# A change to a kernel

A Trainium2 kernel in raw Bass. Each change is traced through the code before it is run; then its result is given, and at the end why.

## The inputs

From the reference program:

~~~python
D_MODEL = 1024
BATCH = 1
SEQ = 512
DEPTH = 2
ATTN_HEADS = 8
ATTN_HEAD_DIM = 64
ATTN_WIDTH = ATTN_HEADS * ATTN_HEAD_DIM
IDX_HEADS = 4
IDX_HEAD_DIM = 64
MAX_TOPK = 256
Q_BLOCK = 128
HGRN_HEADS = 4
HGRN_KEY_DIM = 128
HGRN_VAL_DIM = 128
HGRN_F_WIDTH = HGRN_HEADS * HGRN_KEY_DIM
HGRN_WIDTH = HGRN_HEADS * HGRN_VAL_DIM
HGRN_CHUNK = 64
D_FF = -(-8 * D_MODEL // (3 * 256)) * 256
ROPE_THETA = 10000.0
EPS = 1e-6
IN_WIDTHS = (ATTN_WIDTH, ATTN_WIDTH, ATTN_WIDTH,
             IDX_HEADS * IDX_HEAD_DIM, IDX_HEAD_DIM, IDX_HEADS,
             HGRN_F_WIDTH, HGRN_F_WIDTH, HGRN_WIDTH, HGRN_WIDTH,
             D_MODEL, D_MODEL)
D_IN = sum(IN_WIDTHS)
DEPTH_2 = 1
N_META = 16
GRID_W = 64
HEAD_DIM = 64
A_HEADS = 8
A_KV_HEADS = 2
A_GROUP = A_HEADS // A_KV_HEADS
A_WIDTH = A_HEADS * HEAD_DIM
A_KV_WIDTH = A_KV_HEADS * HEAD_DIM
B_HEADS = 4
B_VDIM = 2 * HEAD_DIM
B_WIDTH = B_HEADS * B_VDIM
MIX_WIDTH = A_WIDTH + B_WIDTH
_drawn_inputs = setup_inputs
def setup_inputs(seed=0):
    out = dict(first_inputs(seed))
    for name, value in second_inputs(seed + 1).items():
        if name != "x":
            out[name + "_2"] = value
    return out
def setup_inputs(seed=0):
    import zlib
    import numpy as np
    out = dict(_drawn_inputs(seed))
    spreads = {}
    factors = {'norm_mix': 4.128,
     'norm_ffn': 3.59,
     'q_norm': 8.0,
     'k_norm': 8.0,
     'hgrn_norm': 8.0,
     'hgrn_lower_bound': 4.838,
     'a_q_norm_g_2': 8.0,
     'a_k_norm_g_2': 8.0,
     'b_lambda_q2_2': 21.706,
     'b_lambda_k2_2': 64.0,
     'meta_tokens_2': 3.763,
     'b_q_norm_g_2': 8.0,
     'b_k_norm_g_2': 8.0,
     'b_lambda_q1_2': 5.399,
     'b_lambda_k1_2': 8.0,
     'b_subln_g_2': 8.0,
     'ffn_norm_g_2': 8.0}
    for name, (base, spread) in spreads.items():
        noise = np.random.default_rng([zlib.crc32(name.encode()), seed]).standard_normal(out[name].shape)
        drawn = base * np.exp(spread * noise) if base else spread * noise
        out[name] = __import__('jax').numpy.asarray(drawn.astype(out[name].dtype))
    for name, factor in factors.items():
        out[name] = (out[name] * factor).astype(out[name].dtype)
    return out
~~~

## The kernel

This version passes the check below. Parts that the changes do not touch are left out, as marked.

~~~python
from contextlib import ExitStack
import numpy as np
import concourse.bass as bass
from concourse import mybir
F32 = mybir.dt.float32
F32R = mybir.dt.float32r
I32 = mybir.dt.int32
ACT = mybir.ActivationFunctionType
ALU = mybir.AluOpType
AX = mybir.AxisListType
P = 128
D = 1024
T = 512
KT = D // P
TB = T // P
LAYERS = 2
# ... lines 17 to 22 left out
AH, AD = 8, 64
IH = 4
HH = 4
WSLOTS = 6
TURNS = 6
# ... lines 28 to 30 left out
NKEYS = [P * (b + 1) for b in range(TB)]
# ... lines 32 to 40 left out
V_W = 79
META = 16
TM = T + META
L2 = LAYERS
GRID = 64
# ... lines 46 to 66 left out
def weight_plan():
    chunks, tiles, ready, midway = [], [], {}, [0]
    def tile(name, bank, chunk_end=True):
# ... lines 70 to 108 left out
    for l in range(LAYERS + 1):
# ... lines 110 to 128 left out
    bank = dict(tiles)
    seq, before, last, used = {}, {}, {}, [0] * NB
    for n, b in tiles:
        before[n], last[b] = last.get(b), n
        seq[n] = used[b]
        used[b] += not counted_apart(n[1])
# ... lines 135 to 140 stand in the diff
PAIRS_A = 4
STEPS = TB * UNITS
LAG = 2
LAM_INIT = 0.8 - 0.6
# ... lines 145 to 151 left out
def program(nc, wst, xin, pos, cst, vec, cst2, meta, gates, out):
    chunks, index, ready, bankof, seq, before = weight_plan()
    ctx = ExitStack()
    with ctx:
        origin = -(-nc.sbuf_base // 32) * 32
        def sbt(name, kb, *dims, dt=F32):
            shape = [P, *dims]
            return nc.alloc_sbuf_tensor_at(name, shape, dt, offset=origin + int(kb * 1024))
        x_sb = sbt("x_sb", 0, KT, T)
        h_hi = sbt("h_hi", 16, KT, T, dt=F32R)
        h_lo = sbt("h_lo", 32, KT, T, dt=F32R)
# ... lines 163 to 165 left out
        cos_t, sin_t = sbt("cos_t", 96, T), sbt("sin_t", 98, T)
        rstd = sbt("rstd", 100, T)
        kc = sbt("kc", 102, C_W)
        vecs = sbt("vecs", 106.28125, V_W)
        small = sbt("small", 106.625, 128)
        WK = 107.25
# ... lines 172 to 175 left out
        v_sb = sbt("v_sb", WK + 40, 4, T)
        iqk = sbt("iqk", WK + 48, 3, T)
        score = sbt("score", WK + 54, 3, T)
        bias_t = sbt("bias_t", WK + 60, 1280)
# ... lines 180 to 187 stand in the diff
        b_sb = sbt("b_sb", WK + 32, 4, T)
        xl = [sbt("xl0", WK + 24, 4, T), sbt("xl1", WK + 56, 4, T)]
        hv_sb = sbt("hv_sb", WK + 40, 4, T)
        a_sb = sbt("a_sb", WK + 48, 4, T)
# ... lines 192 to 217 left out
        raw2 = [sbt(f"raw2{i}", WK + 51 + 2 * i, T) for i in range(TURNS)]
# ... lines 219 to 221 left out
        rot2 = [sbt(f"rot2{i}", WK + 75 + 2 * i, T) for i in range(TURNS)]
# ... lines 223 to 226 left out
        vmz = sbt("vmz", WK + 40.5, P)
        osq2, ors2 = sbt("osq2", WK, T), sbt("ors2", WK + 2, T)
        posi = sbt("posi", WK, T, dt=I32)
        ang, kk, rr, rc = (sbt(f"ang{i}", WK + 2 + 2 * i, T) for i in range(4))
# ... lines 231 to 236 stand in the diff
        ones, ident, block, causal = (kc[:, P * i:P * i + P] for i in range(4))
        inv = kc[:, C_INV:C_INV + 1]
        eps = small[:, 127:128]
        def sem(name):
            return ctx.enter_context(nc.semaphore(name))
# ... lines 242 to 245 left out
        w_used = sem("w_used")
        acc_ready = sem("acc_ready")
# ... lines 248 to 251 left out
        tab_done = sem("tab_done")
        x_new = sem("x_new")
        x_half = sem("x_half")
        sq_ready = sem("sq_ready")
        sum_done = sem("sum_done")
        ms_done = sem("ms_done")
        rstd_ready = sem("rstd_ready")
        ht_ready = sem("ht_ready")
# ... lines 260 to 265 stand in the diff
        rope_done = sem("rope_done")
        iwt_ready = sem("iwt_ready")
        is_ready = sem("is_ready")
        relu_ready = sem("relu_ready")
        relu_used = sem("relu_used")
# ... lines 271 to 290 left out
        cross_taken = sem("cross_taken")
# ... lines 292 to 307 left out
        ysp_lo = sem("ysp_lo")
# ... lines 309 to 368 left out
        def chain(eng, s):
            n = [0]
            def step(ins):
                n[0] += 1
                ins.then_inc(s, 1)
                return n[0]
            def after(k):
                eng.wait_ge(s, k)
            return step, after
        @blk.sync
        def _(eng):
# ... lines 380 to 387 left out
            with eng.Fori(1, rounds) as r:
                for s in range(WSLOTS):
                    eng.wait_ge(w_used, r * WSLOTS + (s + 1 - WSLOTS))
                    load(r * WSLOTS + s, s)
            for c in range(rounds * WSLOTS, len(chunks)):
                eng.wait_ge(w_used, c - WSLOTS + 1)
                load(c, c % WSLOTS)
            for i in range(KT):
                eng.wait_ge(x_new, 16 * LAYERS + KT + i + 1)
# ... lines 397 to 446 left out
        def _(eng):
            step, after = chain(eng, astep)
            eng.dma_start(kc[:, :], cst).then_inc(in_dma, 16)
            eng.dma_start(vecs[:, :], vec).then_inc(in_dma, 16)
            eng.dma_start(posi[:, :], pos.to_broadcast([P, T])).then_inc(pos_dma, 16)
            lbv = [small[:, 64 + 4 * i:68 + 4 * i] for i in range(8)]
            def tables():
                eng.wait_ge(tab_done, 1)
                eng.activation(lbv[1], lbv[1], ACT.Exp).then_inc(tab_done, 1)
                eng.activation(lbv[2], lbv[2], ACT.Exp).then_inc(tab_done, 1)
                eng.wait_ge(tab_done, 4)
                eng.activation(lbv[6], lbv[6], ACT.Ln).then_inc(tab_done, 1)
                eng.wait_ge(tab_done, 6)
                eng.activation(sin_t[:, :], rr[:, :], ACT.Sin).then_inc(tab_done, 1)
                eng.activation(cos_t[:, :], rc[:, :], ACT.Sin).then_inc(tab_done, 1)
# ... lines 462 to 465 left out
            def free(ins, name):
                ins.then_inc(acc_free[bankof[name]], 1)
            def square(n, j, half=None):
# ... lines 469 to 477 left out
                dst = sqb[j % 2] if j else ssum
                cols = slice(0, T) if half is None else HALVES[half]
                eng.activation(dst[:, cols], x_sb[:, j, cols], ACT.Square).then_inc(sq_ready, 1)
# ... lines 481 to 487 left out
            def normalise(n):
                square(n, 7, 0)
                for half, cols in enumerate(HALVES):
                    eng.wait_ge(ms_done, rstd_before(n) + half + 1)
                    after(step(eng.activation(rstd[:, cols], bank(6 + half, 0, HALF), ACT.Ln, scale=1.0 / D, bias=eps)))
                    eng.activation(rstd[:, cols], rstd[:, cols], ACT.Exp, scale=-0.5).then_inc(rstd_ready, 1)
                    for j in range(KT):
                        if half == 0 and j == 5:
                            square(n, 7, 1)
                        eng.wait_ge(ht_ready, 16 * (n // 2) + 8 * half + j + 1)
                        eng.activation(h_hi[:, j, cols], htb[j % 2][:, cols], ACT.Copy).then_inc(hi_ready, 1)
            def scaled_top(n, j):
                if n == 2 * L2 + 1:
                    eng.wait_ge(w_used, index[(L2, "wo7")] + 1)
# ... lines 502 to 504 left out
                eng.activation(h_hi[:, j, :], x_sb[:, j, :], ACT.Copy, scale=vecs[:, g:g + 1]).then_inc(hi_ready, 1)
            def norm_behind(n):
# ... lines 507 to 522 left out
                eng.activation(bank(6), rstd[:, :], ACT.Copy).then_inc(rstd_ready, 1)
            def exchange(g, src, w=T):
                dst = (rot if g < R0 else rot2)[g % TURNS]
                for odd in range(2):
                    eng.dma_start(dst[odd::2, 0:w], src[1 - odd::2, 0:w]).then_inc(rot_dma[g % TURNS], 16)
            def ffn(l):
                def tile(r, s):
# ... lines 530 to 532 left out
                    eng.activation(a_hi[:, bass.ds(r * 2 + s, 1), :].rearrange("p o t -> p (o t)"), ft[s][:, :], ACT.Copy)\
# ... lines 534 to 537 left out
            def head_norm_2(r):
                w = 5 * META if R2_NAMES[r] == "mk" else T
                eng.wait_ge(rms_ready, Q0 + r + 1)
                if r >= 2:
                    eng.wait_ge(rope_done, R0 + r - 1)
                after(step(eng.activation(rrs2[r % 2][:, 0:w], bank(6 + r % 2, 0, w), ACT.Ln, scale=1.0 / AD, bias=eps)))
                eng.activation(rrs2[r % 2][:, 0:w], rrs2[r % 2][:, 0:w], ACT.Exp, scale=-0.5).then_inc(rrs_ready, 1)
            for l in range(LAYERS):
# ... lines 546 to 551 stand in the diff
                        iw_rows = slice(AD, AD + IH)
                        eng.activation(iwt[iw_rows, :], a[iw_rows, :], ACT.Copy, scale=1.0 / 16).then_inc(iw_ready, 1)
                    free(eng.activation(raw[r % TURNS][:, :], a, ACT.Copy), (l, n))
                    taken(eng, (l, n))
                    exchange(11 * l + r, raw[r % TURNS])
                eng.wait_ge(rope_done, 11 * l + 1)
                eng.dma_start(iqk[AD:P, 0, :], iqk[0:AD, 0, :]).then_inc(ik_dma, 16)
                def qk_copy(i):
# ... lines 560 to 562 left out
                    if r >= TURNS:
                        eng.wait_ge(rope_done, 11 * l + r - TURNS + 1)
                    free(eng.activation(raw[r % TURNS][:, :], a, ACT.Copy), n)
                    taken(eng, n)
                    exchange(11 * l + r, raw[r % TURNS])
                def qk_square(i):
# ... lines 569 to 572 left out
                    eng.activation(rsq[i % 2][:, :], raw[r % TURNS][:, :], ACT.Square).then_inc(rsq_ready, 1)
                def qk_norm(i):
                    eng.wait_ge(rms_ready, 8 * l + i + 1)
                    dst = q_sb[:, i, :] if i < 4 else k_sb[:, i - 4, :]
                    after(step(eng.activation(dst, bank(6 + i % 2), ACT.Ln, scale=1.0 / AD, bias=eps)))
                    eng.activation(dst, dst, ACT.Exp, scale=-0.5).then_inc(rrs_ready, 1)
# ... lines 579 to 587 stand in the diff
                    if i + 3 < 8:
                        qk_copy(i + 3)
                    qk_square(i)
                    if i:
                        qk_norm(i - 1)
                qk_norm(7)
                for t in range(TB):
                    free(eng.activation(v_sb[:, t, :], acc((l, f"v{t}")), ACT.Copy), (l, f"v{t}"))
                for i in range(4):
                    free(eng.activation(f_sb[:, i, :], acc((l, f"f{i}")), ACT.Copy), (l, f"f{i}"))
                def results(p):
                    eng.wait_ge(y_ready, 4 * l + p + 1)
                    eng.activation(ya[:, p, :], bank(6), ACT.Copy).then_inc(y_taken, 1)
                def exps(p, lo, hi):
                    eng.wait_ge(negm_ready, 4 * l + p + 1)
                    for n in range(lo, hi):
                        b, i = n // 2, n % 2
                        x = p_sb[i][:, b, 0:NKEYS[b]]
                        eng.activation(x, x, ACT.Exp, scale=AD ** -0.5, bias=small[:, 8 + n:9 + n],
                                       accum_out=small[:, 32 + n:33 + n]).then_inc(p_exp, 1)
                def turned(p):
                    for b in range(TB):
# ... lines 610 to 612 left out
                        eng.activation(pt_sb[0][:, 0:b + 1, b * P:(b + 1) * P],
                                       bank(TURN_BANKS[b % 2][0], 0, NKEYS[b]).rearrange("p (k q) -> p k q", q=P),
                                       ACT.Copy).then_inc(t_taken[0], 1)
# ... lines 616 to 678 left out
                def split_y(i):
# ... lines 680 to 682 left out
                    eng.activation(h_hi[:, i, :], src, ACT.Copy).then_inc(ysp_hi, 1)
                for h in range(HH):
# ... lines 685 to 687 left out
                    eng.activation(cross[h % 2][:, :], bank(2 + 2 * (h % 2), 0, 768), ACT.Copy).then_inc(cross_taken, 1)
                    gate_step(9 + h)
                    if h == HH - 1:
                        eng.wait_ge(w_used, index[(l, "gate15")] + 1)
# ... lines 692 to 708 left out
                def fetch(i):
# ... lines 710 to 712 left out
                    elif i == 0:
                        eng.wait_ge(gate_out[0], 128 * (l + 1))
                        eng.wait_ge(gate_out[1], 128 * (l + 1))
                        eng.wait_ge(ysp_lo, 8 * (l + 1))
# ... lines 717 to 725 left out
                for i in range(KT):
# ... lines 727 to 729 left out
                    eng.activation(m_hi[:, i, :], mt[i % 2][:, :], ACT.Copy).then_inc(m_top, 1)
                    if i + 2 < KT:
                        fetch(i + 2)
                if l == LAYERS - 1:
                    eng.wait_ge(yh_ready, 4 * LAYERS)
# ... lines 735 to 748 left out
            for r in range(len(R2_NAMES)):
                n = (L2, R2_NAMES[r])
                w = 5 * META if n[1] == "mk" else T
                if n[1] == "mk":
                    acc(n)
                    eng.activation(kmt[0:META, :], ps[0:META, 3 * 512:3 * 512 + 5 * P], ACT.Copy).then_inc(kmt_ready, 1)
# ... lines 755 to 758 left out
                if r >= TURNS:
                    eng.wait_ge(rope_done, R0 + r - TURNS + 1)
# ... lines 761 to 765 left out
                eng.activation(rsq2[r % 2][:, 0:w], raw2[r % TURNS][:, 0:w], ACT.Square).then_inc(rsq_ready, 1)
# ... lines 767 to 771 left out
            eng.activation(vmz[0:META, 0:AD], acc((L2, "vam"))[0:META, 0:AD], ACT.Copy).then_inc(vz_ready, 1)
# ... lines 773 to 788 left out
            def turned(t):
# ... lines 790 to 796 left out
                eng.activation(pt2[0][:, :, b * P:(b + 1) * P], bank(4).rearrange("p (k q) -> p k q", q=P),
                               ACT.Copy).then_inc(t2_taken[0], 1)
            def turned_meta(u):
                rows = 2 * META if u < PAIRS_A else META
                eng.wait_ge(tm_ready, u + 1)
                eng.activation(ptm[0:rows, :], bank(6)[0:rows, :], ACT.Copy).then_inc(tm_taken, 1)
            def result(u):
                eng.wait_ge(y2_ready, u + 1)
                if u < PAIRS_A:
                    eng.activation(h_hi[:, u, :], bank(7), ACT.Copy).then_inc(ysp_hi, 1)
                    return
                h = u - PAIRS_A
                if h:
                    eng.wait_ge(ysp_lo, 8 * L2 + 4 + h)
                eng.activation(osb2[:, :], bank(7), ACT.Copy).then_inc(y2_taken, 1)
# ... lines 812 to 817 left out
            def result_split(h):
                eng.wait_ge(yb_ready, h + 1)
                eng.activation(h_hi[:, 4 + h, :], osb2[:, :], ACT.Copy).then_inc(ysp_hi, 1)
            eng.wait_ge(rope_done, R0 + len(R2_NAMES))
# ... lines 822 to 838 left out
        def _(eng):
# ... lines 840 to 849 left out
            def norm(n, between={}):
                g = V_NORM + 8 * n
                for half, cols in enumerate(HALVES):
                    eng.wait_ge(rstd_ready, rstd_before(n) + half + 1)
# ... lines 854 to 886 left out
            def tables():
# ... lines 888 to 891 left out
                eng.tensor_tensor(lbv[2], b1, lbv[0], ALU.subtract).then_inc(tab_done, 1)
                eng.wait_ge(tab_done, 3)
# ... lines 894 to 901 left out
                eng.tensor_scalar(lbv[6], lbv[3], 2.0 ** -60, None, ALU.max).then_inc(tab_done, 1)
                eng.wait_ge(tab_done, 5)
# ... lines 904 to 909 left out
                eng.tensor_scalar(rc[:, :], rc[:, :], float(np.pi), float(-np.pi), ALU.min, ALU.max).then_inc(tab_done, 1)
                eng.wait_ge(tab_done, 8)
            def add_square(n, j):
# ... lines 913 to 916 left out
                eng.tensor_tensor(ssum[:, :], ssum[:, :], sqb[j % 2][:, :], ALU.add).then_inc(sum_done, 1)
            def residual(l, kind, i, half=None):
                a = acc((l, f"{kind}{i}" + ("b" if half else "")))
                if half is None:
                    eng.tensor_tensor(x_sb[:, i, :], x_sb[:, i, :], a, ALU.add).then_inc(x_new, 1)
                else:
                    x = x_sb[:, i, HALVES[half]]
                    eng.tensor_tensor(x, x, a[:, 0:HALF], ALU.add).then_inc(x_new if half else x_half, 1)
# ... lines 925 to 944 left out
            def ffn(l):
                chunk0 = index[(l, "g0")]
                eng.wait_ge(rstd_ready, rstd_before(2 * l + 1) + 1)
                def tile(r, s):
                    b = bankof[(l, f"g{s}")]
                    eng.wait_ge(w_used, r * 4 + (chunk0 + 2 * s + 1))
# ... lines 951 to 953 left out
                    eng.wait_ge(w_used, r * 4 + (chunk0 + 2 * s + 2))
# ... lines 955 to 981 left out
            def rope_2(r):
                n = R2_NAMES[r]
                taken(eng, (L2, n))
                if r:
                    eng.wait_ge(rope_done, R0 + r)
# ... lines 987 to 998 left out
                eng.wait_ge(rot_dma[(R0 + r) % TURNS], 32 * ((R0 + r) // TURNS + 1))
# ... lines 1000 to 1006 left out
                if n == "mk":
                    v6 = lambda t: t[:, 0:5 * META].rearrange("p (k t) -> p k t", t=META)
                    ins = eng.tensor_tensor(kab[:, :, T:TM], v6(rt3), v6(rrs2[r % 2]), ALU.mult)
                elif n[0] == "k":
                    ins = eng.tensor_tensor(kab[:, int(n[2]) + (n[1] == "b"), 0:T], rt3[:, :], rrs2[r % 2][:, :],
                                            ALU.mult)
                else:
                    ins = eng.scalar_tensor_tensor(qab[:, int(n[2]) + 4 * (n[1] == "b"), :], rt3[:, :], AD ** -0.5,
                                                   rrs2[r % 2][:, :], ALU.mult, ALU.mult)
                ins.then_inc(rope_done, 1)
# ... lines 1017 to 1028 left out
            def difference(t):
# ... lines 1030 to 1034 left out
                eng.scalar_tensor_tensor(x[:, 2 * b, :], x[:, 2 * b, :], small[:, 32 + c:33 + c], x[:, 2 * b + 1, :],
                                         ALU.mult, ALU.add).then_inc(wb_ready, 1)
            def turned(t):
# ... lines 1038 to 1046 left out
            def result_lower(u):
                eng.wait_ge(ysp_hi, 8 * L2 + u + 1)
                eng.tensor_tensor(h_lo[:, u, :], bank(7) if u < PAIRS_A else osb2[:, :], h_hi[:, u, :].bitcast(F32),
                                  ALU.subtract).then_inc(ysp_lo, 1)
# ... lines 1051 to 1054 left out
            for l in range(LAYERS):
# ... lines 1056 to 1067 left out
                def rope(r):
                    i = r - 3
                    dst = iqk[:, r, :] if r < 3 else q_sb[:, i, :] if i < 4 else k_sb[:, i - 4, :]
                    name = (l, ("ik", "iq0", "iq1")[r] if r < 3 else f"q{i}" if i < 4 else f"k{i - 4}")
                    taken(eng, name)
                    if l or r:
# ... lines 1074 to 1098 stand in the diff
                eng.tensor_copy(small[:, 16:32], bank(6, 0, 16)).then_inc(iwt_ready, 1)
                eng.wait_ge(iwt_ready, 2 * l + 2)
                last = {}
                for u in range(12):
                    b, h = 1 + u // 4, u % 4
                    nk = NKEYS[b]
# ... lines 1105 to 1114 stand in the diff
                for b in (1, 2, 3):
                    dg = score[:, b - 1, b * P:(b + 1) * P]
                    last[b] = step(eng.tensor_tensor(dg, dg, causal, ALU.add))
                m8 = {b: small[:, 32 + 8 * (b - 1):40 + 8 * (b - 1)] for b in (1, 2, 3)}
                for i in range(8):
                    for _ in range(2):
                        for b in (1, 2, 3):
                            after(last[b])
                            last[b] = step(eng.max(m8[b], score[:, b - 1, 0:NKEYS[b]]))
                        for b in (1, 2, 3):
                            after(last[b])
                            s = score[:, b - 1, 0:NKEYS[b]]
                            last[b] = step(eng.match_replace(s, m8[b], s, MARK))
                    rope(3 + i)
                for b in (1, 2, 3):
                    after(last[b])
                    k = step(eng.tensor_scalar(bias_t[:, BOFF[b]:BOFF[b] + NKEYS[b]], score[:, b - 1, 0:NKEYS[b]],
                                               -2.0e38, NEG, ALU.is_gt, ALU.mult))
                after(k)
                for p in range(PAIRS_1):
                    if p:
                        eng.wait_ge(t_ready[0], 16 * l + 4 * p)
                    for n in range(8):
                        b, i = n // 2, n % 2
                        nk = NKEYS[b]
                        eng.wait_ge(s_ready, 32 * l + 8 * p + n + 1)
                        eng.tensor_tensor_reduce(p_sb[i][:, b, 0:nk], bank(SCORE_BANKS[b % 2][i], 0, nk),
                                                 bias_t[:, BOFF[b]:BOFF[b] + nk], 1.0, MARK,
                                                 ALU.add, ALU.max, small[:, n:n + 1]).then_inc(s_taken, 1)
# ... lines 1144 to 1151 left out
                    for b in range(TB):
# ... lines 1153 to 1155 left out
                        eng.tensor_copy(pt_sb[1][:, 0:b + 1, b * P:(b + 1) * P],
                                        bank(TURN_BANKS[b % 2][1], 0, NKEYS[b]).rearrange("p (k q) -> p k q", q=P)).then_inc(t_taken[1], 1)
# ... lines 1158 to 1175 left out
                eng.tensor_tensor(fl, fl, xf[1], ALU.add).then_inc(prep_v, 1)
# ... lines 1177 to 1220 left out
                for i in range(LEVELS + 1):
                    exponent(i + 2)
                    eng.wait_ge(lv_mm, 8 * l + i + 1)
                    if i == 0:
                        m = ident.bitcast(I32)
                        for n in range(16):
                            ins = eng.copy_predicated(af[:, n * P:(n + 1) * P], m, ps[:, 1024 + n * P:1024 + (n + 1) * P])
                            if n < 15:
                                step(ins)
                    else:
# ... lines 1231 to 1238 left out
                        ins = eng.copy_predicated(o, m, src)
                    ins.then_inc(lv_taken, 1)
# ... lines 1241 to 1248 left out
                def lower_y(i):
                    eng.wait_ge(ysp_hi, 8 * l + i + 1)
                    src = ya[:, i, :] if i < 4 else yh[:, i - 4, :]
                    eng.tensor_tensor(h_lo[:, i, :], src, h_hi[:, i, :].bitcast(F32), ALU.subtract).then_inc(ysp_lo, 1)
# ... lines 1253 to 1264 left out
                for i in range(KT):
                    eng.wait_ge(gate_act, 2 * (8 * l + i + 1))
                    a = acc((l, f"pa{i}"))
                    eng.tensor_tensor(mt1[:, :], a, stage[i % 2][0][:, :], ALU.mult)\
                       .then_inc(acc_free[bankof[(l, f"pa{i}")]], 1)
# ... lines 1270 to 1273 left out
                    eng.tensor_tensor(mt[i % 2][:, :], mt1[:, :], mt2[:, :], ALU.add).then_inc(m_ready, 1)
# ... lines 1275 to 1307 left out
        def _(eng):
            def begin(name):
                if before[name] is not None:
                    taken(eng, before[name])
                return bank(bankof[name])
            def product(o, w_h, w_l, x_h, x_l, first, final, tokens_stationary=False):
                terms = ((w_l, x_h), (w_h, x_l), (w_h, x_h))
                for i, (w, x) in enumerate(terms):
                    if tokens_stationary:
                        w, x = x, w
                    m = eng.matmul(o, w, x, start=first and i == 0, stop=final and i == 2)
                return m
            def weights(c, k, w=P):
                s = c % WSLOTS
                return w_hi[s][:, k * w:(k + 1) * w], w_lo[s][:, k * w:(k + 1) * w]
            def chunk(name):
                c = index[name]
                eng.wait_ge(w_ready, 2 * c + 2)
                return c
# ... lines 1327 to 1330 left out
            def gemm(name, x_h=h_hi, x_l=h_lo):
                c = half_chunk(name)
                o = begin(name)
                for k in range(KT):
                    if k == KT // 2:
                        chunk(name)
                    m = product(o, *weights(c, k), x_h[:, k, :], x_l[:, k, :], k == 0, k == KT - 1)
                m.then_inc(w_used, 1)
            def gemm_first(names, n):
                cs = [chunk(x) for x in names]
                os = [begin(x) for x in names]
                for half, cols in enumerate(HALVES):
                    for k in range(KT):
                        if half == 0 and k == 4:
                            mean_square(n, 1)
                        eng.wait_ge(h_ready, tiles_before(n) + 8 * half + k + 1)
                        for c, o in zip(cs, os):
                            m = product(o[:, cols], *weights(c, k), h_hi[:, k, cols], h_lo[:, k, cols],
                                        k == 0, k == KT - 1)
                            if half and k == KT - 1:
                                m.then_inc(w_used, 1)
            def gemm_tokens(l, n, then=None):
                for c4 in range(4):
                    c = half_chunk((l, f"{n}{c4}"))
                    for t in range(TB):
                        o = begin((l, f"{n}{t}")) if c4 == 0 else bank(t)
                        for j in range(2):
                            if t == 0 and j == 1:
                                chunk((l, f"{n}{c4}"))
                            k = 2 * c4 + j
                            toks = slice(t * P, (t + 1) * P)
                            m = product(o, *weights(c, j, 512), h_hi[:, k, toks], h_lo[:, k, toks],
                                        k == 0, k == KT - 1, True)
                        if t == TB - 1:
                            m.then_inc(w_used, 1)
                        elif c4 == 3:
                            m.then_inc(acc_ready, 1)
                    if then:
                        then(c4)
            def mean_square(n, half=None):
                cols = slice(0, T) if half is None else HALVES[half]
                if half and n == 2 * L2:
                    eng.wait_ge(lam_exp, 1)
                o = bank(6) if half is None else bank(6 + half, 0, HALF)
                eng.wait_ge(sum_done, sums_before(n) + KT - 2)
                eng.matmul(o, ones, ssum[:, cols], start=True, stop=False)
                eng.wait_ge(sq_ready, squares_before(n) + KT + (1 if half else 0))
                eng.matmul(o, ones, sqb[1][:, cols], start=False, stop=True).then_inc(ms_done, 1)
            def meta_sums():
                eng.wait_ge(mm_sq, 1)
# ... lines 1381 to 1386 stand in the diff
            def wide(l, i, r):
                for n in "gu":
                    name = (l, f"{n}{i}")
                    c, b = index[name], bankof[name]
# ... lines 1391 to 1395 left out
                    for k in range(KT):
                        if k == KT // 2:
                            eng.wait_ge(w_ready, r * 24 + (2 * c + 2))
                        m = product(bank(b), *weights(c, k), h_hi[:, k, :], h_lo[:, k, :], k == 0, k == KT - 1)
                    m.then_inc(w_used, 1)
            def ffn(l):
                cs = [chunk((l, n)) for n in ("g0", "u0")]
                os = [begin((l, n)) for n in ("g0", "u0")]
                for k in range(KT):
# ... lines 1405 to 1407 left out
                    for c, o in zip(cs, os):
                        m = product(o, *weights(c, k), h_hi[:, k, :], h_lo[:, k, :], k == 0, k == KT - 1)
                        if k == KT - 1:
                            m.then_inc(w_used, 1)
                for n in ("g1", "u1"):
                    gemm((l, n))
# ... lines 1414 to 1416 left out
                for i in range(2 + (FT - 2) // 6 * 6, FT):
                    gemm((l, f"g{i}"))
                    gemm((l, f"u{i}"))
                for n in range(KT - len(tail(l, "dn"))):
                    o = begin((l, f"dn{n}"))
                    for k in range(FT):
# ... lines 1423 to 1425 left out
                        elif i % 8 == 4:
                            chunk((l, f"dn{i // 8}"))
                        if n == 0:
                            eng.wait_ge(act_split, FT * l + k + 1)
                        m = product(o, *weights(c, i % 8), a_hi[:, k, :], a_lo[:, k, :], k == 0, k == FT - 1)
                        if i % 8 == 7:
                            m.then_inc(w_used, 1)
                        elif k == FT - 1:
# ... lines 1434 to 1439 stand in the diff
                        for k in range(FT):
                            i = n * FT + k
                            c = index[(l, f"dn{i // 8}")] if half else chunk((l, f"dn{i // 8}"))
                            if half and k == FT // 2:
                                mean_square(2 * l + 2, 0)
                            m = product(o, *weights(c, i % 8), a_hi[:, k, cols], a_lo[:, k, cols], k == 0, k == FT - 1)
                            if half and i % 8 == 7:
                                m.then_inc(w_used, 1)
                        if not half:
                            m.then_inc(acc_ready, 1)
            for l in range(LAYERS):
                if l == 0:
# ... lines 1452 to 1454 left out
                    for n in ("iq1", "q0"):
                        gemm((l, n))
                else:
                    gemm_first([(l, n) for n in ("ik", "iq0", "iq1")], 2 * l)
                    gemm((l, "q0"))
# ... lines 1460 to 1465 left out
                gemm((l, "q1"))
                eng.wait_ge(iw_ready, l + 1)
                rows = slice(AD, AD + IH)
                for t in range(TB):
                    m = eng.transpose(bank(6, IH * t, IH), iwt[rows, t * P:(t + 1) * P], ident[rows, rows])
                m.then_inc(iwt_ready, 1)
                gemm((l, "q2"))
# ... lines 1473 to 1487 stand in the diff
                gemm_tokens(l, "v", lambda c4: head_sums(7 + c4))
                def scores(p):
                    for n in range(8):
                        b, i = n // 2, n % 2
# ... lines 1492 to 1499 left out
                        rows = slice(64 * i, 64 * i + 64)
                        eng.matmul(bank(SCORE_BANKS[b % 2][i], 0, NKEYS[b]), q_sb[rows, p, b * P:(b + 1) * P],
                                   k_sb[rows, p, 0:NKEYS[b]], start=True, stop=True).then_inc(s_ready, 1)
                for i in range(4):
                    gemm((l, f"f{i}"))
                eng.wait_ge(rope_done, 11 * (l + 1))
                eng.wait_ge(rrs_ready, 8 * (l + 1))
                def values(p):
# ... lines 1508 to 1511 left out
                    for kb in range(TB):
                        for i in range(2):
                            h, rows = 2 * p + i, slice(64 * i, 64 * i + 64)
# ... lines 1515 to 1582 left out
                for h in range(HH):
                    if h >= 2:
                        eng.wait_ge(cross_taken, 4 * l + h - 1)
                    pairs = ((0, 1), (0, 2), (1, 2), (0, 3), (1, 3), (2, 3))
                    for n, (a, b) in enumerate(pairs):
# ... lines 1588 to 1595 left out
                    eng.wait_ge(cross_taken, 4 * l + h + 1)
                    if h >= 2:
                        eng.wait_ge(ors_ready, 4 * l + h - 1)
                    for b in range(TB):
                        for a in range(b + 1):
                            vt = hv_sb[:, a, h * P:(h + 1) * P]
                            mat = a_sb[:, h, b * P:(b + 1) * P] if a == b else \
# ... lines 1603 to 1620 stand in the diff
                    eng.wait_ge(m_split, 8 * l + k + 1)
                    for c, o in zip(cs, os):
                        m = product(o, *weights(c, k), m_hi[:, k, :], m_lo[:, k, :], k == 0, k == KT - 1)
                        if k == KT - 1:
                            m.then_inc(w_used, 1)
                for i in range(2, KT):
                    gemm((l, f"wo{i}"), m_hi, m_lo)
# ... lines 1628 to 1630 left out
            def meta_keys(i, name):
                c = index[name]
                for k in range(KT):
                    m = product(ps[0:META, 3 * 512 + P * i:3 * 512 + P * (i + 1)], *weights(c, k), hm_hi[:, k, :],
                                hm_lo[:, k, :], k == 0, k == KT - 1, True)
                m.then_inc(w_used, 1)
# ... lines 1637 to 1643 left out
            for i in range(4):
                gemm((L2, f"qb{i}"))
# ... lines 1646 to 1675 left out
            m.then_inc(w_used, 1)
            head_sums_2(13)
            for c4 in range(4):
                c = chunk((L2, f"vb{c4}"))
                for t in range(TB + 1):
# ... lines 1681 to 1690 left out
                    if t == TB:
                        m.then_inc(w_used, 1)
                    elif c4 == 3:
                        m.then_inc(acc_ready, 1)
            def scores_2(t):
# ... lines 1696 to 1701 left out
                for part in (slice(0, T), slice(T, TM)):
                    for i in range(2):
                        rows = slice(64 * i, 64 * i + 64)
# ... lines 1705 to 1737 left out
            def values(u):
# ... lines 1739 to 1745 left out
                elif u <= PAIRS_A:
                    eng.wait_ge(ysp_lo, 8 * L2 + u)
                else:
                    eng.wait_ge(y2_taken, u - PAIRS_A)
                if u < PAIRS_A:
                    rows = [slice(64 * i, 64 * i + 64) for i in range(2)]
# ... lines 1752 to 1767 left out
            eng.wait_ge(rope_done, R0 + len(R2_NAMES))
# ... lines 1769 to 1783 left out
            for k in range(KT):
                if k == 2:
                    o_square_2(HH - 1)
                eng.wait_ge(ysp_lo, 8 * L2 + k + 1)
                for i in range(4):
                    m = product(bank(i), *weights(cs[i], k), h_hi[:, k, :], h_lo[:, k, :], k == 0, k == KT - 1)
                    if k == KT - 1:
                        m.then_inc(w_used, 1)
# ... lines 1792 to 1798 left out
A_ORDER = np.arange(AH * AD).reshape(2, 4, AD).transpose(1, 0, 2).reshape(-1)
def weight_stream(w_in, w_pa, w_ph, w_out, w_ffn_in, w_ffn_out, w_in_2, w_out_2, w_gate_2, w_up_2, w_down_2):
# ... lines 1801 to 1804 left out
    for c, (l, name) in enumerate(chunks):
# ... lines 1806 to 1822 left out
        elif kind == "wo":
            rows = np.concatenate([A_ORDER, np.arange(512, 1024)]) if l == L2 else np.arange(1024)
# ... lines 1825 to 1853 left out
def constants_2():
# ... lines 1855 to 1859 left out
    rows, cols = np.floor(t / GRID).astype(np.float32), (np.arange(T) % GRID).astype(np.float32)
# ... lines 1861 to 1909 left out
~~~

## The check

Each version is built for the chip and then run in the instruction-level simulator with its race detector on. The run must end, and the outputs must be finite and agree with the reference within bounds. A version can fail by a data race, a semaphore race, a deadlock, NaN or inf, wrong values, a read of memory that it has not written, or a refusal by the build. The simulator fills memory that was never written with NaN and refuses most reads of bytes that still belong to an earlier tile.

## Change 1, to the kernel above

~~~diff
--- before.py
+++ after.py
@@ -135,6 +135,7 @@
     index = {n: i for i, n in enumerate(chunks)}
     return chunks, index, ready, bank, seq, before
 PAIRS_1 = AH // 2
+RELU_BANKS = (6, 7, 4)
 SCORE_BANKS = ((3, 7), (1, 2))
 TURN_BANKS = ((1, 2), (4, 5))
 UNITS = 8
@@ -180,8 +181,7 @@
         rot = [sbt(f"rot{i}", WK + (65, 67, 69, 71, 12, 14)[i], T) for i in range(TURNS)]
         raw = [sbt(f"raw{i}", WK + (73, 75, 95, 97, 8, 10)[i], T) for i in range(TURNS)]
         rsq = [sbt(f"rsq{i}", WK + 77 + 2 * i, T) for i in range(2)]
-        rt1, rt2 = sbt("rt1", WK + 85, T), sbt("rt2", WK + 87, T)
-        relu_t = [sbt(f"relu{i}", WK + 89 + 2 * i, T) for i in range(2)]
+        rt2 = sbt("rt2", WK + 87, T)
         iwt = sbt("iwt", WK + 93, T)
         p_sb = [sbt("p_sb0", WK + 73, 4, T), sbt("p_sb1", WK + 48, 4, T)]
         pt_sb = [sbt("pt_sb0", WK + 81, 4, T), sbt("pt_sb1", WK + 65, 4, T)]
@@ -231,6 +231,9 @@
         ps = ctx.enter_context(nc.psum_tensor("ps", [P, 8 * 512], F32))
         def bank(b, lo=0, n=512):
             return ps[:, 512 * b + lo:512 * b + lo + n]
+        def relu_tile(u, nk):
+            return bank(RELU_BANKS[u % 3], 0, nk)
+        rope_cos, rope_sin = bank(4), bank(5)
         def score_tile(u, i):
             at = 0 if i == 0 else 1024 - META + 512 if u < PAIRS_A else 1024
             return ps[:, at:at + TM]
@@ -260,6 +263,7 @@
         hi_ready = sem("hi_ready")
         h_ready = sem("h_ready")
         rot_dma = [sem(f"rot_dma{i}") for i in range(TURNS)]
+        sin_ready = sem("sin_ready")
         rsq_ready = sem("rsq_ready")
         rms_ready = sem("rms_ready")
         rrs_ready = sem("rrs_ready")
@@ -546,6 +550,7 @@
                 norm(2 * l)
                 if l == 0:
                     tables()
+                eng.activation(rope_sin, sin_t[:, :], ACT.Copy).then_inc(sin_ready, 1)
                 for r, n in enumerate(("ik", "iq0", "iq1")):
                     a = acc((l, n))
                     if r == 0:
@@ -579,9 +584,7 @@
                 for u in range(12):
                     nk = NKEYS[1 + u // 4]
                     eng.wait_ge(is_ready, 12 * l + u + 1)
-                    if u >= 2:
-                        eng.wait_ge(relu_used, 12 * l + u - 1)
-                    eng.activation(relu_t[u % 2][:, 0:nk], bank(6 + u % 2, 0, nk), ACT.Relu).then_inc(relu_ready, 1)
+                    eng.activation(relu_tile(u, nk), relu_tile(u, nk), ACT.Relu).then_inc(relu_ready, 1)
                 for i in range(3):
                     qk_copy(i)
                 for i in range(8):
@@ -1074,25 +1077,27 @@
                         eng.wait_ge(rope_done, 11 * l + r)
                     g = 11 * l + r
                     turned = rot[g % TURNS]
+                    if r == 0:
+                        eng.wait_ge(sin_ready, l + 1)
                     if r < 3:
-                        step(eng.tensor_tensor(rt1[:, :], raw[r % TURNS][:, :], cos_t[:, :], ALU.mult))
+                        step(eng.tensor_tensor(rope_cos, raw[r % TURNS][:, :], cos_t[:, :], ALU.mult))
                         eng.wait_ge(rot_dma[g % TURNS], 32 * (g // TURNS + 1))
-                        b = step(eng.tensor_tensor(rt2[:, :], turned[:, :], sin_t[:, :], ALU.mult))
+                        b = step(eng.tensor_tensor(rt2[:, :], turned[:, :], rope_sin, ALU.mult))
                     else:
                         v, vp = (V_QG + l, V_QGP + l) if i < 4 else (V_KG + l, V_KGP + l)
-                        step(eng.scalar_tensor_tensor(rt1[:, :], raw[r % TURNS][:, :], vecs[:, v:v + 1], cos_t[:, :],
+                        step(eng.scalar_tensor_tensor(rope_cos, raw[r % TURNS][:, :], vecs[:, v:v + 1], cos_t[:, :],
                                                       ALU.mult, ALU.mult))
                         eng.wait_ge(rot_dma[g % TURNS], 32 * (g // TURNS + 1))
-                        b = step(eng.scalar_tensor_tensor(rt2[:, :], turned[:, :], vecs[:, vp:vp + 1], sin_t[:, :],
+                        b = step(eng.scalar_tensor_tensor(rt2[:, :], turned[:, :], vecs[:, vp:vp + 1], rope_sin,
                                                           ALU.mult, ALU.mult))
                     after(b)
                     if r < 3:
                         rows = slice(0, AD if r == 0 else P)
-                        eng.tensor_tensor(dst[rows, :], rt1[rows, :], rt2[rows, :], ALU.add).then_inc(rope_done, 1)
+                        eng.tensor_tensor(dst[rows, :], rope_cos[rows, :], rt2[rows, :], ALU.add).then_inc(rope_done, 1)
                     else:
-                        after(step(eng.tensor_tensor(rt1[:, :], rt1[:, :], rt2[:, :], ALU.add)))
+                        after(step(eng.tensor_tensor(rope_cos, rope_cos, rt2[:, :], ALU.add)))
                         eng.wait_ge(rrs_ready, 8 * l + i + 1)
-                        eng.tensor_tensor(dst, rt1[:, :], dst, ALU.mult).then_inc(rope_done, 1)
+                        eng.tensor_tensor(dst, rope_cos, dst, ALU.mult).then_inc(rope_done, 1)
                 for r in range(3):
                     rope(r)
                 eng.wait_ge(iwt_ready, 2 * l + 1)
@@ -1105,10 +1110,10 @@
                     w = small[:, 16 + 4 * b + h:17 + 4 * b + h]
                     eng.wait_ge(relu_ready, 12 * l + u + 1)
                     if h == 0:
-                        ins = eng.tensor_scalar(score[:, b - 1, 0:nk], relu_t[u % 2][:, 0:nk], w, None, ALU.mult)
+                        ins = eng.tensor_scalar(score[:, b - 1, 0:nk], relu_tile(u, nk), w, None, ALU.mult)
                     else:
                         eng.wait_ge(relu_used, 12 * l + u)
-                        ins = eng.scalar_tensor_tensor(score[:, b - 1, 0:nk], relu_t[u % 2][:, 0:nk], w,
+                        ins = eng.scalar_tensor_tensor(score[:, b - 1, 0:nk], relu_tile(u, nk), w,
                                                        score[:, b - 1, 0:nk], ALU.mult, ALU.add)
                     ins.then_inc(relu_used, 1)
                 eng.wait_ge(relu_used, 12 * (l + 1))
@@ -1381,6 +1386,7 @@
                 for j in range(KT):
                     m = eng.matmul(bank(7, 0, META), ones, sqm[:, j, :], start=j == 0, stop=j == KT - 1)
                 m.then_inc(mm_ms, 1)
+            def lam_sums():
                 eng.wait_ge(mm_rs, 1)
                 eng.wait_ge(lam_in, 1)
                 eng.matmul(bank(7, 64, 2), ones, small[:, 48:50], start=True, stop=True).then_inc(lam_sum, 1)
@@ -1434,6 +1440,8 @@
                             m.then_inc(acc_ready, 1)
                     if n == 0 and l == LAYERS - 1:
                         meta_sums()
+                    if n == 1 and l == LAYERS - 1:
+                        lam_sums()
                 for n in tail(l, "dn"):
                     for half, cols in enumerate(HALVES):
                         o = begin((l, f"dn{n}" + ("b" if half else "")))[:, 0:HALF]
@@ -1473,15 +1481,21 @@
                 eng.wait_ge(iwt_ready, 2 * l + 2)
                 eng.wait_ge(rope_done, 11 * l + 3)
                 eng.wait_ge(ik_dma, 16 * (l + 1))
+                c = chunk((l, "q3"))
+                q3 = begin((l, "q3"))
                 for u in range(12):
                     b, h = 1 + u // 4, u % 4
                     rows = slice(64 * (h % 2), 64 * (h % 2) + 64)
-                    if u >= 2:
-                        eng.wait_ge(relu_ready, 12 * l + u - 1)
-                    eng.matmul(bank(6 + u % 2, 0, NKEYS[b]), iqk[rows, 1 + h // 2, b * P:(b + 1) * P],
+                    if u >= 3:
+                        eng.wait_ge(relu_used, 12 * l + u - 2)
+                    eng.matmul(relu_tile(u, NKEYS[b]), iqk[rows, 1 + h // 2, b * P:(b + 1) * P],
                                iqk[rows, 0, 0:NKEYS[b]], start=True, stop=True).then_inc(is_ready, 1)
-                gemm((l, "q3"))
-                eng.wait_ge(relu_ready, 12 * (l + 1))
+                    if u in range(2, 2 + KT):
+                        k = u - 2
+                        m = product(q3, *weights(c, k), h_hi[:, k, :], h_lo[:, k, :], k == 0, k == KT - 1)
+                        if k == KT - 1:
+                            m.then_inc(w_used, 1)
+                eng.wait_ge(relu_used, 12 * (l + 1))
                 for i in range(4):
                     gemm((l, f"k{i}"))
                     head_sums(3 + i)
@@ -1603,18 +1617,23 @@
                                 cross[h % 2][:, pairs.index((a, b)) * P:(pairs.index((a, b)) + 1) * P]
                             m = eng.matmul(bank(6 + h % 2, b * P, P), vt, mat, start=a == 0, stop=a == b)
                     m.then_inc(o_ready, 1)
+                def projected(i, half):
+                    c = chunk((l, f"pr{i}"))
+                    o = begin((l, f"{('pa', 'ph')[half]}{i}"))
+                    for k in range(4):
+                        kk = 4 * half + k
+                        eng.wait_ge(ysp_lo, 8 * l + kk + 1)
+                        m = product(o, *weights(c, kk), h_hi[:, kk, :], h_lo[:, kk, :], k == 0, k == 3)
+                    m.then_inc(w_used if half else acc_ready, 1)
+                projected(0, 0)
                 o_square(HH - 1)
-                for i in range(KT):
-                    c = chunk((l, f"pr{i}"))
-                    if i == 1:
-                        eng.wait_ge(cross_taken, 4 * (l + 1))
-                    for half, n in enumerate(("pa", "ph")):
-                        o = begin((l, f"{n}{i}"))
-                        for k in range(4):
-                            kk = 4 * half + k
-                            eng.wait_ge(ysp_lo, 8 * l + kk + 1)
-                            m = product(o, *weights(c, kk), h_hi[:, kk, :], h_lo[:, kk, :], k == 0, k == 3)
-                        m.then_inc(w_used if half else acc_ready, 1)
+                eng.wait_ge(cross_taken, 4 * (l + 1))
+                projected(1, 0)
+                projected(0, 1)
+                projected(1, 1)
+                for i in range(2, KT):
+                    projected(i, 0)
+                    projected(i, 1)
                 cs = [chunk((l, f"wo{i}")) for i in range(2)]
                 os = [begin((l, f"wo{i}")) for i in range(2)]
                 for k in range(KT):
~~~

### Trace

1. Hunks in order.
 - `RELU_BANKS = (6, 7, 4)` is new.
 - SBUF tiles `rt1` and `relu_t` go; `rt2` stays.
 - `relu_tile` (banks 6, 7, 4), `rope_cos` (bank 4) and `rope_sin` (bank 5) are new PSUM views.
 - Semaphore `sin_ready` is new.
 - The ScalarE program gains `eng.activation(rope_sin, sin_t[:, :], ACT.Copy)` in each layer, after `norm` and `tables`.
 - The ScalarE relu runs in place in PSUM, and its `relu_used` wait goes.
 - VectorE `rope` uses `rope_cos` and `rope_sin`; the score accumulation reads `relu_tile`.
 - `meta_sums` is split: `lam_sums` runs after n == 1.
 - TensorE index scores rotate over three banks with the q3 product woven in.
 - Projections become `projected(i, half)` in a new order.

2. Operand legality. `rope_cos` is written by VectorE in fp32 from two SBUF inputs, then read with `rt2` or `dst`, both SBUF. `rope_sin` is read with `turned`, SBUF. In the score update the relu tile is PSUM, while `w` and `score` are SBUF. The PSUM page of the Trainium skill allows one PSUM tensor input to a VectorE instruction and 4-byte writes, so every form is legal. The in-place relu is fp32 from ScalarE, also legal.

3. Relu rotation, layer 0. u = 0, 1, 2 go to banks 6, 7, 4 with no wait. Bank 6 earlier held the `iwt` transposes, which VectorE copied under `iwt_ready` 2; TensorE waits for that. Bank 4 earlier held `rope_cos`; TensorE waits `rope_done` 3, which follows the reads in `rope(0)` to `rope(2)`. At u = 3 it waits `relu_used` 1, so tile 0 has been read. At u = 7 it waits 5, so u = 4 on bank 7 has been read. At u = 11 it waits 9, so u = 8 on bank 4 has been read. In layer 1 the counts start from 12. ScalarE waits `is_ready` u + 1 and VectorE waits `relu_ready` u + 1. The removed ScalarE wait guarded the old SBUF pair and has no remaining target.

4. Can `rope(3)` write bank 4 too early? VectorE passes `eng.wait_ge(relu_used, 12 * (l + 1))` before the top-k loop that calls it, and that count also implies that every matmul and relu finished. Head sums on banks 6 and 7 follow TensorE's own wait for the same count.

5. The woven q3. At u = 2 k is 0, at u = 9 k is 7, and the single `w_used` increment falls there, still after q2's. `chunk` waits for the whole chunk, where `gemm` waited by halves. Can `begin` for q3 deadlock, since it now precedes the scores, and ScalarE copies q0 to q2 only after twelve relus? The tile order is ik, iq0, iq1, q0, q1, q2, q3. The bank assignment is in left-out lines; with four accumulator banks, as `bank(t)` in `gemm_tokens` suggests, the predecessor would be iq1, freed before the relus. No printed line shows a cycle.

6. Are banks 4 and 5 free of others during rope? Accumulator banks for q, k, v and f are not printed in full. `TURN_BANKS` uses 4 and 5, but scores wait `eng.wait_ge(rope_done, 11 * (l + 1))`, after the last rope. For layer 1, the `rope_sin` write follows `norm(2)`, which needs the finished residuals of the feed-forward. No printed access collides.

7. Rope's internal order. `rope_cos` is a step before `b`, and `after(b)` waits a later count of the same chain on a strict FIFO engine; the next rope waits `rope_done`. The semaphore wait in front of the add covers both products. `sin_ready` l + 1 orders the ScalarE write before VectorE's first read; later ropes inherit it.

8. The new read on ScalarE, layer 0. Who orders `sin_t`? The printed lines of `tables` end:
 `eng.activation(sin_t[:, :], rr[:, :], ACT.Sin).then_inc(tab_done, 1)`
 `eng.activation(cos_t[:, :], rc[:, :], ACT.Sin).then_inc(tab_done, 1)`
 The caller then goes on from `tables()` to `eng.activation(rope_sin, sin_t[:, :], ACT.Copy)`. The last wait printed on ScalarE is `tab_done` 6, before the Sin of `sin_t` is issued. The increments 7 and 8 are awaited by VectorE, `eng.wait_ge(tab_done, 8)`, not by ScalarE in any printed line.

9. Does being on one engine order that pair? ScalarE is strict FIFO, which fixes issue order. The VectorE page states that a same-engine read-after-write is unsafe without a semaphore, and reports a ScalarE accumulator output read stale by the next op. The `cos_t` Sin stands between here; on VectorE an intervening op removed the stale read in measurement, but that is no recorded ordering. The kernel treats the case as needing a wait: `after(step(eng.activation(rstd[:, cols], ... ACT.Ln ...)))` precedes the Exp over `rstd`, and `qk_norm` and `head_norm_2` do likewise. Lines 462 to 465, between the `cos_t` line and `free`, are left out; they must also define ScalarE's `acc`, and a wait inside them cannot be excluded. From the printed lines nothing orders write and read. In layer 1 many later waits lie between.

10. `lam_sums`. It waits `mm_rs` and `lam_in` after n = 1 rather than at once, which only delays it; n = 1 exists if `tail` leaves at least two of eight tiles. `mean_square` for the second half waits `lam_exp` before it takes bank 7. This closes on that wait, as far as `tail` permits.

11. `projected`. The new order is pa0, `o_square`, the cross wait, pa1, ph0, ph1. `acc_ready` is raised by pa0 then pa1, and `w_used` by ph0 then ph1, so both keep their old sequence. pa0 needs `ysp_lo` up to 8l + 4, the attention half. Whether those lower parts precede the last head's square on the other engines lies in left-out lines; nothing printed makes them depend on `o_square(HH - 1)`. pa1 still follows `cross_taken` 4(l + 1).

12. Weighing. Relu rotation, rope banks, q3 and projections close or rest on unseen lines without contrary evidence. The one unclosed access is the ScalarE Copy of `sin_t` in layer 0: its producer runs on the same engine and its completion is not awaited in the printed code. It is met early and on every schedule, so the forecast is a data race on `sin_t`, with the hidden lines after `tables` as the main doubt.

Verdict before the run: it fails with a data race (chance of passing: 42 in 100).

### Result

The version failed with a data race.

~~~text
RaceCondition: Single-core race (core 0)
READ(sin_t_71) without proper synchronization with prior op WRITE(sin_t_71) which is Activation instruction #36, but this READ is only synchronized with Activation instructions through #35.
Prior Instruction I-1076 : ACT Activation wait:S[tab_done]>=6 out=[dt.float32@sin_t_71_set:[[512, 128], [1, 512]]] in=[dt.float32@ang2_184_set:[[512, 128], [1, 512]], 0, 1, 0] func=ActivationFunctionType.Sin  update:S[tab_done]++1
Current Instruction I-1079 : ACT Activation out=[dt.float32@ps_set+2560:[[4096, 128], [1, 512]]] in=[dt.float32@sin_t_71_set:[[512, 128], [1, 512]], 0, 1, 0] func=ActivationFunctionType.Copy  update:S[sin_ready]++1
~~~

## Why change 1 failed

Another version passed the same check. Against the failing version:

~~~diff
--- before.py
+++ after.py
@@ -550,6 +550,7 @@
                 norm(2 * l)
                 if l == 0:
                     tables()
+                    eng.wait_ge(tab_done, 8)
                 eng.activation(rope_sin, sin_t[:, :], ACT.Copy).then_inc(sin_ready, 1)
                 for r, n in enumerate(("ik", "iq0", "iq1")):
                     a = acc((l, n))
~~~

In layer 0 ScalarE runs `tables()`, whose last wait is `eng.wait_ge(tab_done, 6)`. It then issues the Sin into `sin_t`, the Sin into `cos_t`, and then, with no printed wait between, the new `eng.activation(rope_sin, sin_t[:, :], ACT.Copy)`. The message names that pair: I-1076 writes `sin_t` as Activation instruction #36, and I-1079 reads it while ordered only through #35. The two Sin increments raise `tab_done` to 7 and 8; in the printed lines only VectorE waits for 8. In the kernel before the change, `sin_t` was read by VectorE in `rope`, behind that wait; the change moved the first read to ScalarE.

The deciding rule is the checker's, from the message: issue order on one engine does not order a read after a write. The VectorE page says the same of VectorE and reports a ScalarE accumulator output read stale by the next op.

The repair's `eng.wait_ge(tab_done, 8)` sits directly before the Copy and covers both Sins. It is a cure, because the increments fire on completion. Layer 1 needs no repeat.

On a chip the outcome is unclear and not run: the `cos_t` Sin stands between the pair, one intervening op removed the stale read in the VectorE measurement, and no page states a rule for this ScalarE pair.

The trace in hindsight. The forecast was right, by the right cause. Step 8 decided it by finding that ScalarE's last printed `tab_done` wait is 6, and step 9 refused to let queue order close the pair. The message settles the doubt about the unprinted lines after `tables`: nothing in them orders this read, since I-1079 is synchronized only through #35.

Steps 5, 6, 10 and 11 rested partly on left-out lines: the accumulator bank assignment, `tail`, and the order of the lower parts. The passing version leaves all of that code as it was, so under this check those doubts close too. The trace named no second fault.

To carry over. When a change moves the first read of a table to the engine that wrote it, look for a wait or an explicit drain on that engine that covers the producing instruction; a wait that another engine performs does not by itself cover the new reader.
